# A change to a kernel

A Trainium2 kernel in raw Bass. Each change is traced through the code before it is run; then its result is given, and at the end why.

## The inputs

From the reference program:

~~~python
D_MODEL = 1024
BATCH = 1
SEQ = 256
DEPTH = 2
N_MIXERS = 2
N_ATTN_LAYERS = (DEPTH + 1) // 2
N_MLSTM_LAYERS = DEPTH // 2
DIL_CONFIGS = ((128, 1), (512, 4), (2048, 16))
N_GROUPS = len(DIL_CONFIGS)
ATTN_HEADS = 8
ATTN_HEAD_DIM = 128
ATTN_WIDTH = ATTN_HEADS * ATTN_HEAD_DIM
ATTN_IN_WIDTH = N_GROUPS * 3 * ATTN_WIDTH
ROT_DIM = ATTN_HEAD_DIM // 4
ROPE_THETA = 500000.0
BLOCK = 128
MLSTM_HEADS = 8
MLSTM_QK_DIM = D_MODEL // 2 // MLSTM_HEADS
MLSTM_V_DIM = D_MODEL // MLSTM_HEADS
QK_WIDTH = MLSTM_HEADS * MLSTM_QK_DIM
MLSTM_IN_WIDTH = 2 * QK_WIDTH + 2 * D_MODEL + 2 * MLSTM_HEADS
MLSTM_CHUNK = 64
CONV_WIDTH = 4
D_FF = -(-8 * D_MODEL // (3 * 256)) * 256
RMS_EPS = 1e-6
DEPTH_2 = 4
CTX_LEN = 256
GRID_W = 64
N_MIXERS_2 = 3
N_HEADS = 16
HEAD_DIM = D_MODEL // N_HEADS
ATTN_SCALE = HEAD_DIM ** -0.5
WIN_ROWS_MAX = 8
WIN_COLS = 16
RPB_ROWS = 2 * WIN_ROWS_MAX - 1
RPB_COLS = 2 * WIN_COLS - 1
CONF_KERNEL = 31
SHORT_KERNEL = 3
D_FF_2 = 4 * D_MODEL
def setup_inputs(seed=0):
    out = dict(first_inputs(seed))
    for name, value in second_inputs(seed + 1).items():
        if name != "x":
            out[name + "_2"] = value
    return out
def setup_inputs(seed=0):
    import zlib
    import numpy as np
    out = dict(_drawn_inputs(seed))
    spreads = {}
    factors = {'mlstm_ig_bias': 64.0}
    for name, (base, spread) in spreads.items():
        noise = np.random.default_rng([zlib.crc32(name.encode()), seed]).standard_normal(out[name].shape)
        drawn = base * np.exp(spread * noise) if base else spread * noise
        out[name] = jnp.asarray(drawn.astype(out[name].dtype))
    for name, factor in factors.items():
        out[name] = (out[name] * factor).astype(out[name].dtype)
    return out
~~~

## The kernel

This version passes the check below. Parts that the changes do not touch are left out, as marked.

~~~python
from contextlib import ExitStack
import numpy as np
import concourse.bass as bass
from concourse import mybir
F32 = mybir.dt.float32
F32R = mybir.dt.float32r
I32 = mybir.dt.int32
ALU = mybir.AluOpType
ACT = mybir.ActivationFunctionType
AX = mybir.AxisListType
P = 128
D = 1024
KT = 8
S = 256
# ... lines 15 to 25 left out
ROWS = [("attn_norm", 1), ("mlstm_norm", 1), ("mlstm_head_gain", 1), ("ffn_norm", 2), ("final_norm", 1),
# ... lines 27 to 29 left out
ROW = {}
NROW = 0
for _n, _k in ROWS:
    ROW[_n] = NROW
    NROW += _k
def const_layout():
    at, out = 0, {}
# ... lines 37 to 41 left out
def constants():
    lay, width = const_layout()
    c = np.zeros((P, width), np.float32)
    def put(name, a):
        a = np.asarray(a, np.float32)
        at = lay[name][0]
        c[:a.shape[0], at:at + a.shape[1]] = a
    fold = np.zeros((P, 2))
    for g in range(4):
        fold[32 * g, 0] = fold[32 * g + 1, 1] = 1.0
    put("fold", fold)
    put("ident", np.eye(P))
    put("ones", np.ones((P, P)))
    t = np.arange(S)
    masks = []
    for r, window in ((1, 128), (4, 128), (16, 128)):
        dist = t[:, None] - t[None, :]
        ok = (dist >= 0) & (dist % r == 0) & (dist // r <= window)
        masks.append(np.where(ok, 0.0, NEG))
    put("amask", np.concatenate([m[128:, :] for m in masks] + [m[:128, :128] for m in masks], axis=1))
    col = np.arange(64)
    start = np.clip(col - 8, 0, 48)
    ok = (col[None, :] >= start[:, None]) & (col[None, :] < start[:, None] + 16)
    nm = np.where(ok, 0.0, NEG)
    put("nmask", np.concatenate([nm, nm])[::-1])
    keep = t[:, None] <= t[None, :]
    mm = np.where(keep, 0.0, NEG)
    put("mmask", np.concatenate([mm[:128, :], mm[128:, 128:]], axis=1))
    rot = np.zeros((32, 32))
    for i in range(16):
        rot[16 + i, i] = -1.0
        rot[i, 16 + i] = 1.0
    put("rot", rot)
    put("freq", np.array(ROPE_FREQ + ROPE_FREQ, np.float32)[:, None])
    return c
class Step:
    def matmul(self, *a, **k):
        self.op = lambda e: e.matmul(*a, **k)
    def transpose(self, *a, **k):
        self.op = lambda e: e.transpose(*a, **k)
    def activation(self, *a, **k):
        self.op = lambda e: e.activation(*a, **k)
    def tensor_copy(self, *a, **k):
        self.op = lambda e: e.tensor_copy(*a, **k)
    def tensor_tensor(self, *a, **k):
        self.op = lambda e: e.tensor_tensor(*a, **k)
    def tensor_scalar(self, *a, **k):
        self.op = lambda e: e.tensor_scalar(*a, **k)
    def scalar_tensor_tensor(self, *a, **k):
        self.op = lambda e: e.scalar_tensor_tensor(*a, **k)
# ... lines 92 to 107 left out
class Queue:
    def __init__(self, sem, step=1):
        self.sem, self.n, self.ops, self.seen = sem, 0, [], {}
        self.total = 0
    def wait(self, deps):
        for d in flat(deps):
            sem, v = d
            if self.seen.get(sem.name, 0) < v:
                self.seen[sem.name] = v
                self.ops.append(lambda e, sem=sem, v=v: e.wait_ge(sem, v))
    def go(self, fn, *deps):
        self.wait(deps)
        self.ops.append(step(fn))
        self.total += 1
    def do(self, fn, *deps):
        self.wait(deps)
        self.n += 1
        sem, op = self.sem, step(fn)
        self.total += 1
        self.ops.append(lambda e: op(e).then_inc(sem, 1))
        return (sem, self.n)
    def dma(self, out, in_, sem, *deps):
        self.wait(deps)
        self.ops.append(lambda e: e.dma_start(out, in_).then_inc(sem, 16))
# ... lines 132 to 142 left out
HL = 2
NBANK = 6
def allocate(nc, ctx):
    m = Memory()
    lay, width = const_layout()
    def sb(name, shape, dt=F32, stack=ctx):
        return stack.enter_context(nc.sbuf_tensor(name, shape, dt))
    m.width = lay["amask"][0]
    m.cst = sb("cst", [P, m.width])
    m.PV = sb("PV", [P, KT, NROW])
# ... lines 153 to 157 left out
    m.gb = sb("gb", [8, 2])
    m.stat = sb("stat", [P, 64])
    m.X = sb("X", [P, KT, 512])
    m.raw = [sb(f"raw{i}", [P, 2048]) for i in range(RAW)]
    m.hi = [sb(f"hi{i}", [P, 2048], F32R) for i in range(HL)]
    m.lo = [sb(f"lo{i}", [P, 2048], F32R) for i in range(HL)]
    m.XN = sb("XN", [P, 2, KT, 512], F32R)
    m.SQ = sb("SQ", [P, 2, 512])
    m.SA = sb("SA", [P, 512])
    m.RS = sb("RS", [P, 512])
    m.TN = sb("TN", [P, 2, 512])
# ... lines 169 to 177 stand in the diff
        ("PT1", [P, 2, 3, 384], F32), ("RT", [32, 2, 512], F32))
    m.HF, m.SG = phase(("HF", [P, 2, 22, S], F32R), ("SG", [P, 2, 2, S], F32))
    m.CB, m.QKM, m.VM, m.SO, m.HS, m.WT, m.G8, m.AC, m.HT, m.SG1 = phase(
# ... lines 181 to 187 stand in the diff
        ("PT2", [P, 2, 4, S], F32))
    m.H2, m.RL = phase(("H2", [P, 2, 2, KT, 512], F32R), ("RL", [P, 4, 512], F32))
    m.U, m.CV, m.AB, m.SGM = phase(
        ("U", [P, KT, 2, 286], F32), ("CV", [P, KT, 512], F32), ("AB", [P, 2, 2, 512], F32),
# ... lines 192 to 201 stand in the diff
def program(m, T, units):
    pe, act, dve, pool = (Queue(m.sem[n]) for n in ("pe", "act", "dve", "pool"))
    sp = Queue(None)
    ps = m.ps
    bank_free = [None] * 8
    state = {"bank": 0, "unit": 0, "next": 0, "halved": 0, "last": 0, "pre": 0, "pace": 0.0, "credit": 0.0}
    order = []
    raw_free = [None] * RAW
    raw_count = [0] * RAW
    raw_known = set()
    hl_free = [None] * HL
    hl_slot = {}
    ready_at = {}
    background = []
    pend = []
    def cst(name, rows=P):
        at, w = m.lay[name]
        assert at < m.width
        return m.cst[0:rows, at:at + w]
    ident, ones = cst("ident"), cst("ones")
    def pv(name, k, i=0):
        r = ROW[name] + i
        return m.PV[:, k, r:r + 1]
    def bank():
        b = state["bank"]
# ... lines 227 to 233 stand in the diff
        raw_count[r] += 16
        sp.dma(m.raw[r][:, 0:n].rearrange("p (k n) -> p k n", k=kt), src, m.sem[f"raw{r}"], raw_free[r])
        landed = (m.sem[f"raw{r}"], raw_count[r])
        if whole:
            ready_at[j] = [landed]
            return
        h = state["halved"] % HL
        state["halved"] += 1
        hl_slot[j] = h
# ... lines 243 to 258 stand in the diff
        n = kt * cols
        if units is not None:
            assert units[j][1:] == (kt, cols, whole)
            if not whole:
                state["last"] = j
            held = sum(not units[i][3] for i in range(state["last"], state["next"]))
            while state["next"] < len(units):
# ... lines 266 to 272 stand in the diff
            return j, m.raw[j % RAW][:, 0:n].rearrange("p (k n) -> p k n", k=kt)
        h = hl_slot.get(j, 0)
        return j, m.hi[h][:, 0:n].rearrange("p (k n) -> p k n", k=kt), \
            m.lo[h][:, 0:n].rearrange("p (k n) -> p k n", k=kt)
    def ready(j, k, kt):
        if units is not None:
            pe.wait([ready_at[j][0 if k < (kt + 1) // 2 else -1]])
    def used(j, tok, whole=False):
        if whole:
            raw_free[j % RAW] = tok
            raw_known.add(j)
        else:
            hl_free[hl_slot.get(j, 0)] = tok
    def advance(n=1):
        for _ in range(n):
            if background and next(background[0], None) is None:
                background.pop(0)
    def flush():
        todo = list(pend)
        pend.clear()
        for f in todo:
            f()
    def weight(w, k0, kt, c0, cols):
        return w[k0:k0 + kt * P, c0:c0 + cols].rearrange("(k p) n -> p k n", p=P)
    def mm3(out, whi, wlo, xhi, xlo, first, last, signal=False):
        pairs = [(whi, xhi), (whi, xlo), (wlo, xhi)]
        tok = None
        for i, (a, b) in enumerate(pairs):
            f = (lambda e, a=a, b=b, i=i: e.matmul(out, a, b, start=first and i == 0, stop=last and i == 2))
            if (last or signal) and i == 2:
# ... lines 303 to 306 left out
    def beside():
        state["credit"] += state["pace"]
        n, state["pre"] = state["pre"], 0
        if n == 0 and state["credit"] >= 1:
            state["credit"] -= 1
            n = 1
        for _ in range(min(n, state["until"] - mod_next[0])):
            mod_unit()
    def linear(w, k0, kt, c0, cols, xhi, xlo, xtok, evac, adv=1, outer=False):
        j, hi, lo = take(weight(w, k0, kt, c0, cols), kt, cols)
        beside()
        n = xhi(0).shape[-1]
        tiles = list(range(cols // P))
        for group in ([tiles] if outer else [[t] for t in tiles]):
            banks = [bank() for _ in group]
            toks = [None] * len(group)
            for k in range(kt):
                pe.wait([xtok[k]])
# ... lines 325 to 334 left out
    def linear_tok(w, c0, cols, ntt, xtok, evac, adv=1):
        j, hi, lo = take(weight(w, 0, KT, c0, cols), KT, cols)
        beside()
        for t in range(ntt):
            b, acc = bank()
            acc = acc[:, 0:cols]
            for k in range(KT):
                pe.wait([xtok[k]])
# ... lines 343 to 354 left out
    stat = {"tok": None}
    NP = 6
    def sumsq(src, i, n, tok):
        buf = i % 2
        dst = m.SA[:, 0:n] if i == 0 else m.SQ[:, buf, 0:n]
        a = act.do(lambda e: e.activation(dst, src, ACT.Square), tok, sa_free[0] if i == 0 else sq_free[buf])
        if i == 0:
            stat["sa"] = a
            return
        if i < NP:
            stat["sa"] = pool.do(lambda e: e.tensor_tensor(m.SA[:, 0:n], m.SA[:, 0:n], dst, ALU.add), a, stat["sa"])
            sq_free[buf] = stat["sa"]
            return
        sa = stat["sa"]
        def later():
            if i == NP:
                sa_free[0] = pe.do(lambda e: e.matmul(ps[6][:, 0:n], ones, m.SA[:, 0:n], start=True, stop=False),
                                   sa, bank_free[6])
            stat["tok"] = pe.do(lambda e: e.matmul(ps[6][:, 0:n], ones, dst, start=False, stop=i == KT - 1), a)
            sq_free[buf] = stat["tok"]
        pend.append(later)
    def total(src, i, n, tok):
        def later():
            stat["tok"] = pe.do(lambda e: e.matmul(ps[6][:, 0:n], ones, src, start=i == 0, stop=i == KT - 1),
                                tok, bank_free[6] if i == 0 else None)
        pend.append(later)
    def rstd(n, count, out):
        t = act.do(lambda e: e.activation(out, ps[6][:, 0:n], ACT.Ln, bias=m.eps[:, 0:1], scale=1.0 / count),
                   stat["tok"], eps_tok, rs_free[0])
        bank_free[6] = t
        return act.do(lambda e: e.activation(out, out, ACT.Exp, scale=-0.5), t)
    rs_free = [None]
    tn_free = [None] * 2
    def halves(dst_hi, dst_lo, src, tok, free=None):
        a = act.do(lambda e: e.activation(dst_hi, src, ACT.Copy), tok, free)
        d = dve.do(lambda e: e.tensor_tensor(dst_lo, src, dst_hi.bitcast(F32), ALU.subtract), a, tok, free)
        return d
    def norm(n, gain, shift=None, fillers=2):
        flush()
        free = (m.sem["pe"], pe.n)
        r = rstd(n, D, m.RS[:, 0:n])
        streams = [(0, n)] if shift is None else [(s * S, (s + 1) * S) for s in range(n // S)]
        split = [None] * KT
        toks = [None] * KT
        for k in range(KT + 1):
            if k < KT:
                buf = k % 2
                hs = []
                for s, (a, b) in enumerate(streams):
# ... lines 404 to 406 left out
                    hi, tn = m.XN[:, 0, k, a:b], m.TN[:, buf, a:b]
# ... lines 408 to 414 left out
            if k:
# ... lines 416 to 418 left out
                for s, (a, b) in enumerate(streams):
                    hi, lo, tn = m.XN[:, 0, i, a:b], m.XN[:, 1, i, a:b], m.TN[:, buf, a:b]
# ... lines 421 to 431 left out
    def residual(j, n, gate, acc, tok, last):
        if gate is None:
            t = dve.do(lambda e: e.tensor_tensor(m.X[:, j, 0:n], acc, m.X[:, j, 0:n], ALU.add), tok)
        else:
            for s in range(n // S):
                t = dve.do(lambda e, s=s: e.scalar_tensor_tensor(
                    out=m.X[:, j, s * S:(s + 1) * S], in0=acc[:, s * S:(s + 1) * S], scalar=gate(j, s),
                    in1=m.X[:, j, s * S:(s + 1) * S], op0=ALU.mult, op1=ALU.add), tok)
        if last:
            sumsq(m.X[:, j, 0:n], j, n, t)
# ... lines 442 to 447 left out
    state["until"] = 48
    state["pace"] = 0.31
    marks = []
    def note(name):
        marks.append((name, pe.total))
    note("setup")
    ld = m.sem["ld"]
    nld = [0]
# ... lines 456 to 469 stand in the diff
    loaded = [(ld, nld[0]), consts]
# ... lines 471 to 490 stand in the diff
    mod_free = [None, None]
    mod_tok = [None] * 4
    gs_tok = [None] * 4
    def mod_unit():
        n = mod_next[0]
# ... lines 496 to 498 left out
        layer, c = n // 24, n % 24
        j, raw = take(weight(T["mod_w_2"][layer], 0, KT, c * 256, 256), KT, 256, True)
        b, acc = bank()
        if units is not None:
            pe.wait(ready_at[j])
        pe.wait([cond[0]])
        for k in range(KT):
            g = 32 * (k % 4)
            f = (lambda e: e.matmul(acc[g:g + 32, 0:256], m.sc[:, k, :], raw[:, k, :], start=k < 4, stop=k >= 4))
            if k < KT - 1:
                pe.go(f)
            else:
                tok = pe.do(f)
        used(j, tok, True)
# ... lines 513 to 518 stand in the diff
                q = pe.do(lambda e: e.matmul(ps[7][:, o:o + 2], m.macc[:, buf, i * P:(i + 1) * P], cst("fold"),
                                             start=True, stop=True),
                          t, consts, bank_free[7] if c == 0 else None)
            mod_free[buf] = q
            if c == 23:
                finish(layer, q)
        pend.append(later)
    def finish(layer, tok):
        r = ROW["mod_b_2"] + 6 * layer
        biased = []
        for i in range(6):
            bias = m.PV[:, :, r + i:r + i + 1].broadcast_to([P, KT, 2])
            biased.append(dve.do(lambda e: e.tensor_tensor(
                m.mod[:, layer, i * KT:(i + 1) * KT, :],
                ps[7][:, i * 16:(i + 1) * 16].rearrange("p (k s) -> p k s", s=2), bias, ALU.add), tok, pv_tok))
        bank_free[7] = biased
        for w, name in ((0, "norm1_g_2"), (1, "norm2_g_2")):
            i = 1 + 3 * w
            r = ROW[name] + layer
            gain = m.PV[:, :, r:r + 1].broadcast_to([P, KT, 2])
            t = dve.do(lambda e, w=w, i=i, gain=gain: e.scalar_tensor_tensor(
                out=m.gs[:, layer, w, :, :], in0=m.mod[:, layer, i * KT:(i + 1) * KT, :], scalar=1.0, in1=gain,
                op0=ALU.add, op1=ALU.mult), biased)
        mod_tok[layer] = t
    def modcol(layer, i):
        return lambda k, s: m.mod[:, layer, i * KT + k, s:s + 1]
    def fill(n):
        for _ in range(n):
            mod_unit()
            flush()
    def drain(n=0):
        while background:
            advance()
            if n:
                mod_unit()
# ... lines 554 to 559 stand in the diff
    sc_tok = act.do(lambda e: e.activation(m.sc[:, :, 0:2], m.PV[:, :, c0:c0 + 2], ACT.Silu), pv_tok, sc_zero)
    cond[0] = sc_tok
    A = m.ang
    arrived = (m.sem["pos"], 16)
    t = dve.do(lambda e: e.tensor_copy(A[:, 0, :], m.pos[:, :]), arrived)
    t = dve.do(lambda e: e.tensor_scalar(A[:, 1, :], A[:, 0, :], cst("freq", 32), None, ALU.mult), t, loaded)
    t = dve.do(lambda e: e.tensor_scalar(A[:, 2, :], A[:, 1, :], float(1.0 / (2.0 * np.pi)), ROUND,
                                         ALU.mult, ALU.add), t)
    t = dve.do(lambda e: e.tensor_scalar(A[:, 2, :], A[:, 2, :], ROUND, None, ALU.subtract), t)
    for part in (TWO_PI_A, TWO_PI_B, TWO_PI_C):
        t = dve.do(lambda e, part=part: e.scalar_tensor_tensor(
            out=A[:, 1, :], in0=A[:, 2, :], scalar=-part, in1=A[:, 1, :], op0=ALU.mult, op1=ALU.add), t)
    t = dve.do(lambda e: e.tensor_scalar(A[:, 1, :], A[:, 1, :], 3.1415925, -3.1415925, ALU.min, ALU.max), t)
    t = dve.do(lambda e: e.scalar_tensor_tensor(out=A[:, 3, :], in0=A[:, 1, :], scalar=-1.0, in1=A[:, 1, :],
                                                op0=ALU.mult, op1=ALU.max), t)
    t = dve.do(lambda e: e.tensor_scalar(A[:, 3, :], A[:, 3, :], -1.0, float(np.pi / 2), ALU.mult, ALU.add), t)
    act.do(lambda e: e.activation(m.rope[:, 0, :], A[:, 3, :], ACT.Sin), t)
    rope_tok = act.do(lambda e: e.activation(m.rope[:, 1, :], A[:, 1, :], ACT.Sin), t)
    tables(LNEXP)
    xhi, xlo = xn(0, S)
    w = T["attn_w_in"][0]
    scale = float(P) ** -0.5
# ... lines 582 to 586 left out
    def attend1(pair, qk_tok, v_tok):
        pbuf = pair % 2
        probs = {}
        def scores(h):
# ... lines 591 to 598 left out
            at = 0
            toks = []
            for n, part in enumerate(parts):
# ... lines 602 to 604 left out
                end = o + width
# ... lines 606 to 623 left out
        def turn(h):
# ... lines 625 to 658 left out
    for pair in range(4):
# ... lines 660 to 662 left out
        for g in range(3):
            for which in range(2):
# ... lines 665 to 672 left out
                def rotate(dst=dst, got=got, qk_tok=qk_tok):
# ... lines 674 to 686 left out
                    qk_tok.append(dve.do(lambda e: e.tensor_tensor(dst[0:32, :, :], dst[0:32, :, :], rt,
                                                                   ALU.add), t1, t2))
                pend.append(rotate)
            col = ((g * 3 + 2) * 8 + pair * 2) * P
            def evac(t, acc, tok):
                r = act.do(lambda e: e.activation(m.V1[:, pbuf, t, g, :], acc, ACT.Copy), tok, qk_free[pbuf])
                v_tok.append(r)
                return r
            linear_tok(w, col, 256, 2, xt, evac)
        flush()
        assert not background
        background.append(attend1(pair, qk_tok, v_tok))
    note("attn last")
# ... lines 700 to 703 left out
                return residual(c * 2 + t, n, gate, acc, tok, True)
            linear(wsrc, 0, KT, c * 256, 256, xh, xl, xtok, evac, outer=outer and c == 0)
    note("attn out")
    mh, ml = xn(S, 512)
    grow(mh, ml, otoks, S, None, T["attn_w_out"][0])
    def swiglu(layer):
# ... lines 710 to 716 stand in the diff
        tables(SILU)
        htok = [None] * 22
        note("ffn in")
        sg_free = [None] * 2
        sg_tok = {}
        for j in range(11):
# ... lines 723 to 726 left out
            def evac_u(t, acc, tok):
                buf = j % 2
                r = dve.do(lambda e: e.tensor_tensor(m.SG[:, buf, t, :], acc, m.SG[:, buf, t, :], ALU.mult),
                           tok, sg_tok[t])
                i = 2 * j + t
                htok[i] = halves(m.HF[:, 0, i, :], m.HF[:, 1, i, :], m.SG[:, buf, t, :], r)
                if t == 1:
                    sg_free[buf] = [htok[i - 1], htok[i]]
# ... lines 735 to 742 stand in the diff
            banks = [bank(), bank()]
            for part, (k0, kt) in enumerate(((0, 8), (8, 8), (16, 6))):
                j, hi, lo = take(weight(wo, k0 * P, kt, c * 256, 256), kt, 256)
                beside()
                for t in range(2):
                    acc = banks[t][1][:, 0:S]
                    for k in range(kt):
                        kk = k0 + k
                        pe.wait([htok[kk]])
                        ready(j, k, kt)
                        tok = mm3(acc, hi[:, k, t * P:(t + 1) * P], lo[:, k, t * P:(t + 1) * P],
                                  m.HF[:, 0, kk, :], m.HF[:, 1, kk, :], kk == 0, kk == 21, k == kt - 1)
                    if kk == 21:
                        if t == 0:
# ... lines 757 to 770 stand in the diff
    xhi, xlo = xn(0, S)
    w = T["mlstm_w_in"][0]
    pads = pool.do(lambda e: e.memset(m.CB[:, :, 0:3], 0.0), xt)
    one8 = pool.do(lambda e: e.memset(m.G8[:, 7, :], 1.0), xt)
    vone = pool.do(lambda e: e.memset(m.VM[:, :, :, P:P + 1], 1.0), xt)
    j, hi, lo = take(weight(w, 0, KT, 3072, 16), KT, 16)
    beside()
    gbanks = []
    for i in range(2):
        b, acc = bank()
        for k in range(KT):
            pe.wait([xt[k]])
            ready(j, k, KT)
            tok = mm3(acc[0:8, 0:S], hi[:, k, i * 8:i * 8 + 8], lo[:, k, i * 8:i * 8 + 8], xhi(k), xlo(k),
                      k == 0, k == KT - 1)
        gbanks.append((b, acc, tok))
# ... lines 787 to 789 left out
    z = dve.do(lambda e: e.tensor_scalar(G[:, 0, :], gbanks[1][1][0:8, 0:S], m.gb[:, 1:2], None, ALU.add),
               gbanks[1][2], loaded, xt[KT - 1])
    bank_free[gbanks[1][0]] = z
# ... lines 793 to 803 left out
    bank_free[gbanks[0][0]] = At
# ... lines 805 to 811 left out
        b, acc = bank()
# ... lines 813 to 820 left out
        bank_free[b] = [t, t2]
# ... lines 822 to 828 left out
    def cells():
# ... lines 830 to 854 left out
        def cell(h):
# ... lines 856 to 870 left out
            sq = [act.do(lambda e: e.activation(m.HT[:, buf, i, :], num[:, i, 0:P], ACT.Square,
                                                scale=st[:, 4 + i:5 + i], accum_out=st[:, 6 + i:7 + i]),
# ... lines 873 to 877 left out
            last = [act.do(lambda e: e.activation(m.HT[:, buf, i, :], num[:, i, 0:P], ACT.Copy,
                                                  scale=st[:, 10 + i:11 + i]), t, sq) for i in range(2)]
# ... lines 880 to 920 left out
            r = dve.do(lambda e: e.tensor_scalar(m.QKM[:, k, :], m.CB[:, k, 0:S], pv("mlstm_conv_w", k, 0),
                                                 pv("mlstm_conv_b", k), ALU.mult, ALU.add), got[t], pads)
# ... lines 923 to 956 left out
    background.append(cells())
# ... lines 958 to 965 left out
    grow(mh, ml, otoks, S, None, T["mlstm_w_out"][0])
    swiglu(1)
    fill(48 - mod_next[0])
    state["until"], state["pace"] = 96, 0.0
    note("between")
    flush()
    r = rstd(S, D, m.RS[:, 0:S])
    for k in range(KT):
# ... lines 974 to 980 stand in the diff
        note("na norm")
        xt = norm(512, lambda k, s: m.gs[:, layer, 0, k, s:s + 1], modcol(layer, 0))
        w = T["na_wqkv_2"][slot]
        start = xt[KT - 1]
        tbs = [m.sem["tb0"], m.sem["tb1"]]
        tb_tok = [None] * 16
        tb_free = [None, None]
        nmask = cst("nmask").unsqueeze(1).broadcast_to([P, 4, 64])
        zero = pool.do(lambda e: e.memset(m.TB[:, :, :, S:512], 0.0), xt)
        def table(i):
            pair, qb = i // 2, i % 2
            buf = i % 2
            rpb = T["na_rpb_2"]
            for hh in range(2):
                h = pair * 2 + hh
                for rr in range(2):
                    base = slot * 7440 + h * 465 + (rr + 6 - 2 * qb) * 31 - 48
                    src = bass.AP(tensor=rpb.tensor, offset=base, ap=[[1, 64], [31, 4], [1, 64]])
                    dst = m.TB[rr * 64:rr * 64 + 64, buf, hh, 0:S].rearrange("p (a c) -> p a c", a=4)
                    pool.dma(dst, src, tbs[buf], start, tb_free[buf])
# ... lines 1001 to 1014 left out
        def attend(group, qt, kt_, vt):
            gb = group % 2
# ... lines 1017 to 1073 left out
            def turn(buf, ready_, blocks, where):
                got = []
                for hh in range(2):
# ... lines 1077 to 1081 left out
                    src = acc[:, :].rearrange("p (k q) -> p k q", q=P)[:, :, ::-1]
# ... lines 1083 to 1135 left out
        for group in range(4):
            gb = group % 2
            qt, kt_, vt = [], [], []
            def evac_q(t, acc, tok):
                r = act.do(lambda e: e.activation(m.QB[:, gb, t, 0:n].rearrange("p (b q) -> p b q", q=P),
                                                  acc.rearrange("p (b q) -> p b q", q=P)[:, :, ::-1], ACT.Copy,
                                                  scale=0.125), tok, in_free[gb])
# ... lines 1143 to 1153 left out
            linear(w, 0, KT, group * 256, 256, xh, xl, xt, evac_q, adv=2, outer=group == 0)
            xh, xl = xn(0, 512)
            linear(w, 0, KT, 1024 + group * 256, 256, xh, xl, xt, evac_k, adv=2)
            linear_tok(w, 2048 + group * 256, 256, 4, xt, evac_v, adv=2)
            flush()
            drain()
            background.append(attend(group, qt, kt_, vt))
        note("na attn")
        drain(8 if layer == 0 else 0)
        note("na out")
        grow(lambda k: m.OB[:, 0, k, 0:n], lambda k: m.OB[:, 1, k, 0:n], otok, n, modcol(layer, 2),
             T["na_wo_2"][slot])
    tb_count = [0, 0]
    def conformer(layer):
        note("cv norm")
        xt = norm(512, lambda k, s: m.gs[:, layer, 0, k, s:s + 1], modcol(layer, 0))
        xh, xl = xn(0, 512)
        w = T["cv_w1_2"][0]
        note("cv w1")
        tables(SIGMOID)
        pads = [pool.do(lambda e, a=a: e.memset(m.U[:, :, :, a:a + 15], 0.0), xt[KT - 1]) for a in (0, 271)]
        ab_free = [None, None]
        cv_tok = [None] * KT
        ut = {}
        def convolve(engines, tiles):
            r = {}
            out = {k: m.CV[:, k, :].rearrange("p (s t) -> p s t", s=2) for k in tiles}
            for i in range(31):
                for q, k in zip(engines, tiles):
                    if i == 0:
                        r[k] = q.do(lambda e: e.tensor_scalar(out[k], m.U[:, k, :, 0:S], pv("cv_dw_2", k, 0),
                                                              pv("cv_dwb_2", k), ALU.mult, ALU.add), ut[k], pads)
                    else:
                        r[k] = q.do(lambda e: e.scalar_tensor_tensor(
                            out=out[k], in0=m.U[:, k, :, i:i + S], scalar=pv("cv_dw_2", k, i), in1=out[k],
                            op0=ALU.mult, op1=ALU.add), r[k])
                    if i == 30:
                        cv_tok[k] = r[k]
                        total(m.CV[:, k, :], k, 512, r[k])
                    if q is dve:
                        yield True
        for c in range(4):
            at = {}
            def evac_a(t, acc, tok):
                at[t] = act.do(lambda e: e.activation(m.AB[:, c % 2, t, :], acc, ACT.Identity,
                                                      bias=pv("cv_b1_2", 2 * c + t, 0)), tok, ab_free[c % 2])
                return at[t]
            def evac_g(t, acc, tok):
                k = 2 * c + t
                r = act.do(lambda e: e.activation(m.SGM[:, t, :], acc, ACT.Sigmoid,
                                                  bias=pv("cv_b1_2", k, 1)), tok, sg_free[t])
                u = dve.do(lambda e: e.tensor_tensor(
                    m.U[:, k, :, 15:271], m.AB[:, c % 2, t, :].rearrange("p (s t) -> p s t", s=2),
                    m.SGM[:, t, :].rearrange("p (s t) -> p s t", s=2), ALU.mult), r, at[t], pads)
                sg_free[t] = u
                if t == 1:
                    ab_free[c % 2] = u
                ut[k] = u
                return r
            if c == 0:
# ... lines 1214 to 1221 stand in the diff
        while mod_next[0] < 96:
            mod_unit()
            advance(3)
            flush()
        drain()
        tables(LNEXP)
        note("cv ln")
        r = act.do(lambda e: e.activation(m.RS[:, :], ps[6][:, :], ACT.Copy, scale=-1.0 / D), stat["tok"], rs_free[0])
        bank_free[6] = r
        for k in range(KT):
            cv_tok[k] = dve.do(lambda e: e.tensor_tensor(m.CV[:, k, :], m.CV[:, k, :], m.RS[:, :], ALU.add), r, cv_tok[k])
            sumsq(m.CV[:, k, :], k, 512, cv_tok[k])
        flush()
        rs_free[0] = cv_tok[KT - 1]
        r = rstd(512, D, m.RS[:, :])
        free = (m.sem["pe"], pe.n)
        toks = []
        for k in range(KT):
            t = dve.do(lambda e: e.scalar_tensor_tensor(out=m.CV[:, k, :], in0=m.CV[:, k, :], scalar=pv("cv_ln_g_2", k),
                                                        in1=m.RS[:, :], op0=ALU.mult, op1=ALU.mult), r, cv_tok[k])
            t = act.do(lambda e: e.activation(m.CV[:, k, :], m.CV[:, k, :], ACT.Silu, bias=pv("cv_ln_b_2", k)), t)
            toks.append(halves(m.XN[:, 0, k, :], m.XN[:, 1, k, :], m.CV[:, k, :], t, free))
        tables(LNEXP)
        rs_free[0] = toks[-1]
        gate = modcol(layer, 2)
        w2 = T["cv_w2_2"][0]
# ... lines 1248 to 1259 left out
    def shortconv(layer):
        note("sc norm")
        xt = norm(512, lambda k, s: m.gs[:, layer, 0, k, s:s + 1], modcol(layer, 0))
# ... lines 1263 to 1265 left out
        pads = [pool.do(lambda e, a=a: e.memset(m.UP[:, :, :, :, a:a + 1], 0.0), xt[KT - 1]) for a in (0, 257)]
# ... lines 1267 to 1294 left out
                r = dve.do(lambda e: e.tensor_scalar(out, m.UP[:, buf, t, :, 0:S], pv("sc_conv_2", k, 0), None,
                                                     ALU.mult), uft[t], pads, co_free[buf])
# ... lines 1297 to 1313 left out
    def mlp(layer, n):
        note("mlp norm")
        xt = norm(n, lambda k, s: m.gs[:, layer, 1, k, s:s + 1], modcol(layer, 3))
# ... lines 1317 to 1339 left out
        def down(q):
            buf = q % 2
            hh, hl = (lambda k: m.H2[:, buf, 0, k, 0:n]), (lambda k: m.H2[:, buf, 1, k, 0:n])
            for c in range(4):
# ... lines 1344 to 1346 left out
                linear(w2, q * D, KT, c * 256, 256, hh, hl, htok[q], evac)
# ... lines 1348 to 1355 left out
    mlp(1, 512)
    shortconv(2)
    mlp(2, 512)
    neighbourhood(3, 1, False)
    mlp(3, S)
# ... lines 1361 to 1379 stand in the diff
    with ExitStack() as ctx:
        m = allocate(nc, ctx)
        units, _ = program(m, T, None)
        _, q = program(m, T, units)
        block = ctx.enter_context(nc.Block())
        @block.sync
        def _(e):
            for f in q["sp"].ops:
                f(e)
        @block.tensor
        def _(e):
# ... lines 1391 to 1393 left out
        def _(e):
            for f in q["act"].ops:
                f(e)
        @block.vector
        def _(e):
            for f in q["dve"].ops:
                f(e)
        @block.gpsimd
# ... lines 1402 to 1427 stand in the diff
~~~

## The check

Each version is built for the chip and then run in the instruction-level simulator with its race detector on. The run must end, and the outputs must be finite and agree with the reference within bounds. A version can fail by a data race, a semaphore race, a deadlock, NaN or inf, wrong values, a read of memory that it has not written, or a refusal by the build. The simulator fills memory that was never written with NaN and refuses most reads of bytes that still belong to an earlier tile.

## Change 1, to the kernel above

~~~diff
--- before.py
+++ after.py
@@ -169,9 +169,8 @@
     def phase(*tensors):
         with ExitStack() as st:
             return [sb(n, s, d, st) for n, s, d in tensors]
-    m.amask, m.rope, m.rows, m.xin, m.pos, m.ang = phase(
-        ("amask", [P, 1152], F32), ("rope", [32, 2, S], F32), ("rows", [P, D], F32), ("xin", [P, 2, D], F32),
-        ("pos", [32, S], I32), ("ang", [32, 4, S], F32))
+    m.amask, m.rope, m.pos, m.ang = phase(
+        ("amask", [P, 1152], F32), ("rope", [32, 2, S], F32), ("pos", [32, S], I32), ("ang", [32, 4, S], F32))
     _, _, m.QK, m.V1, m.PB, m.PT1, m.RT = phase(
         ("amask_", [P, 1152], F32), ("rope_", [32, 2, S], F32),
         ("QK", [P, 2, 3, 2, 2, S], F32), ("V1", [P, 2, 2, 3, 256], F32), ("PB", [P, 2, 1152], F32),
@@ -181,7 +180,6 @@
         ("CB", [P, KT, 260], F32), ("QKM", [P, KT, S], F32), ("VM", [P, 2, 8, P + 1], F32), ("SO", [P, KT, S], F32),
         ("HS", [P, 2, S], F32), ("WT", [P, 2, 384], F32), ("G8", [8, 8, S], F32),
         ("AC", [P, 2, 2, 8], F32), ("HT", [P, 2, 2, P], F32), ("SG1", [P, 2, S], F32))
-    _, _, m.cin = phase(("HF_", [P, 2, 22, S], F32), ("SG_", [P, 2, 2, S], F32), ("cin", [P, 2, D], F32))
     m.QB, m.KB, m.VB, m.OB, m.TB, m.PB2, m.PT2 = phase(
         ("QB", [P, 2, 2, 512], F32), ("KB", [P, 2, 2, 512], F32), ("VB", [P, 2, 4, 256], F32),
         ("OB", [P, 2, KT, 512], F32R), ("TB", [P, 2, 2, 512], F32), ("PB2", [P, 2, 2, 512], F32),
@@ -192,10 +190,9 @@
         ("SGM", [P, 2, 512], F32))
     m.YH, m.CG, m.UP, m.CO = phase(
         ("YH", [P, 2, KT, 512], F32R), ("CG", [P, 2, 2, 512], F32), ("UP", [P, 2, 2, 2, 258], F32), ("CO", [P, 2, 2, 512], F32))
-    m.FO, = phase(("FO", [P, 2, D], F32),)
     m.ps = [ctx.enter_context(nc.psum_tensor(f"ps{i}", [P, 512], F32)) for i in range(8)]
     m.sem = {n: ctx.enter_context(nc.semaphore(f"s_{n}"))
-             for n in ["pe", "act", "dve", "pool", "ld", "x", "ci", "pos", "cst", "tb0", "tb1", "out"]
+             for n in ["pe", "act", "dve", "pool", "ld", "x", "pv", "ci", "pos", "cst", "tb0", "tb1", "out"]
              + [f"raw{i}" for i in range(RAW)]}
     m.lay = lay
     return m
@@ -227,7 +224,7 @@
         state["bank"] = (b + 1) % NBANK
         pe.wait([bank_free[b]])
         return b, ps[b]
-    def bring(j):
+    def bring(j, late):
         src, kt, cols, whole = units[j]
         r = j % RAW
         n = kt * cols
@@ -243,16 +240,23 @@
         raw, hi, lo = m.raw[r], m.hi[h], m.lo[h]
         cuts = [0, (kt + 1) // 2 * cols, n]
         ready_at[j] = []
-        free = []
-        for a, b in zip(cuts, cuts[1:]):
-            t = act.do(lambda e: e.activation(hi[:, a:b], raw[:, a:b], ACT.Copy), landed, hl_free[h])
-            d = dve.do(lambda e: e.tensor_tensor(lo[:, a:b], raw[:, a:b], hi[:, a:b].bitcast(F32), ALU.subtract),
-                       landed, t, hl_free[h])
-            ready_at[j].append(d)
-            free += [t, d]
-        raw_free[r] = free
-        raw_known.add(j)
+        def split():
+            free = []
+            for a, b in zip(cuts, cuts[1:]):
+                t = act.do(lambda e: e.activation(hi[:, a:b], raw[:, a:b], ACT.Copy), landed, hl_free[h])
+                d = dve.do(lambda e: e.tensor_tensor(lo[:, a:b], raw[:, a:b], hi[:, a:b].bitcast(F32), ALU.subtract),
+                           landed, t, hl_free[h])
+                ready_at[j].append(d)
+                free += [t, d]
+            raw_free[r] = free
+            raw_known.add(j)
+        late.append(split)
+    late = []
+    def splits():
+        while late:
+            late.pop(0)()
     def take(src, kt, cols, whole=False):
+        splits()
         j = state["unit"]
         state["unit"] += 1
         order.append((src, kt, cols, whole))
@@ -266,7 +270,9 @@
                 i = state["next"]
                 if i > j and (held + (not units[i][3]) > HL or (i >= RAW and i - RAW not in raw_known)):
                     break
-                bring(i)
+                bring(i, late)
+                if not whole:
+                    splits()
                 held += not units[i][3]
                 state["next"] += 1
         if whole:
@@ -456,14 +462,10 @@
     def load(out, in_, q=act):
         q.dma(out, in_, ld)
         nld[0] += 16
-    sp.dma(m.xin[:, :, :], T["x"][0].rearrange("(t p) d -> p t d", p=P), m.sem["x"])
+    sp.dma(m.X[:, :, 0:S], T["x"], m.sem["x"])
     sp.dma(m.cst[:, :], T["consts"][:, 0:m.width], m.sem["cst"])
-    for name, k in ROWS:
-        src = T[name]
-        r = ROW[name]
-        load(m.rows[r:r + k, :], src)
-    load(m.gb[:, 0:1], T["mlstm_ig_bias"].rearrange("a h -> h a"))
-    load(m.gb[:, 1:2], T["mlstm_fg_bias"].rearrange("a h -> h a"))
+    sp.dma(m.PV[:, :, :], T["params"], m.sem["pv"])
+    load(m.gb[:, :], T["gate_bias"])
     load(m.amask[:, :], T["consts"][:, m.width:m.width + 1152])
     sp.dma(m.pos[:, :], T["positions"].broadcast_to([32, S]), m.sem["pos"])
     consts = (m.sem["cst"], 16)
@@ -471,20 +473,8 @@
     x_in, c_in = (m.sem["x"], 16), (m.sem["ci"], 16)
     eps_tok = dve.do(lambda e: e.memset(m.eps[:, :], 1e-6))
     for j in range(KT):
-        b, acc = bank()
-        for t in range(2):
-            tok = pe.do(lambda e: e.transpose(acc[:, t * P:(t + 1) * P], m.xin[:, t, j * P:(j + 1) * P], ident),
-                        x_in, consts)
-        t = dve.do(lambda e: e.tensor_copy(m.X[:, j, 0:S], acc[:, 0:S]), tok)
-        bank_free[b] = t
-        sumsq(m.X[:, j, 0:S], j, S, t)
-    pv_tok = None
-    for k in range(KT):
-        b, acc = bank()
-        t = pe.do(lambda e: e.transpose(acc[:, 0:NROW], m.rows[0:NROW, k * P:(k + 1) * P], ident[0:NROW, 0:NROW]),
-                  loaded)
-        pv_tok = dve.do(lambda e: e.tensor_copy(m.PV[:, k, :], acc[:, 0:NROW]), t)
-        bank_free[b] = pv_tok
+        sumsq(m.X[:, j, 0:S], j, S, x_in)
+    pv_tok = (m.sem["pv"], 16)
     c0 = ROW["c_2"]
     sc_zero = dve.do(lambda e: e.memset(m.sc[:, :, :], 0.0))
     flush()
@@ -513,6 +503,7 @@
         buf = n % 2
         t = act.do(lambda e: e.activation(m.macc[:, buf, :], acc[:, 0:256], ACT.Copy), tok, mod_free[buf])
         bank_free[b] = t
+        splits()
         def later():
             for i in range(2):
                 o = (2 * c + i) * 2
@@ -554,6 +545,7 @@
                 n -= 1
             flush()
     note("attn norm")
+    dve.wait([pv_tok, x_in])
     tables(LNEXP)
     xt = norm(S, lambda k, s: pv("attn_norm", k))
     tables(SILU)
@@ -710,7 +702,7 @@
         note("ffn")
         xt = norm(S, lambda k, s: pv("ffn_norm", k, layer))
         if layer == 1:
-            pool.dma(m.cin[:, :, :], T["ctx_2"][0].rearrange("(t p) d -> p t d", p=P), m.sem["ci"], xt)
+            pool.dma(m.X[:, :, S:512], T["ctx_2"], m.sem["ci"], xt)
         xhi, xlo = xn(0, S)
         w = T["ffn_w_in"][layer]
         wo = T["ffn_w_out"][layer]
@@ -735,8 +727,6 @@
                 return r
             linear(w, 0, KT, j * 256, 256, xhi, xlo, xt, evac_g, outer=j == 0)
             linear(w, 0, KT, DFF + j * 256, 256, xhi, xlo, xt, evac_u)
-            if layer == 1 and j == 4:
-                background.append(enter_ctx())
         tables(LNEXP)
         note("ffn out")
         for c in range(4):
@@ -757,14 +747,6 @@
                             flush()
                         bank_free[banks[t][0]] = residual(c * 2 + t, S, None, acc, tok, True)
                 used(j, tok)
-    def enter_ctx():
-        for j in range(KT):
-            b, acc = bank()
-            for t in range(2):
-                tok = pe.do(lambda e: e.transpose(acc[:, t * P:(t + 1) * P], m.cin[:, t, j * P:(j + 1) * P], ident),
-                            c_in, consts)
-            bank_free[b] = dve.do(lambda e: e.tensor_copy(m.X[:, j, S:512], acc[:, 0:S]), tok)
-            yield True
     swiglu(0)
     note("mlstm")
     xt = norm(S, lambda k, s: pv("mlstm_norm", k))
@@ -974,7 +956,7 @@
         t = dve.do(lambda e: e.scalar_tensor_tensor(out=m.X[:, k, 0:S], in0=m.X[:, k, 0:S],
                                                     scalar=pv("final_norm", k), in1=m.RS[:, 0:S],
                                                     op0=ALU.mult, op1=ALU.mult), r)
-        sumsq(m.X[:, k, :], k, 512, t)
+        sumsq(m.X[:, k, :], k, 512, [t, c_in])
     rs_free[0] = t
     def neighbourhood(layer, slot, ctx_out):
         n = 512 if ctx_out else S
@@ -1214,8 +1196,8 @@
                 sg_free = [None, None]
             linear(w, 0, KT, c * 256, 256, xh, xl, xt, evac_a, adv=5, outer=c == 0)
             linear(w, 0, KT, 1024 + c * 256, 256, xh, xl, xt, evac_g, adv=5)
-            background.append(convolve((dve, dve), (2 * c, 2 * c + 1)))
-            for _ in range(12):
+            background.append(convolve((dve, pool if c < 2 else dve), (2 * c, 2 * c + 1)))
+            for _ in range((4, 6, 8, 10)[c]):
                 mod_unit()
                 advance(3)
                 flush()
@@ -1361,19 +1343,14 @@
     note("final")
     flush()
     r = rstd(S, D, m.RS[:, 0:S])
-    fo = []
     for k in range(KT):
-        buf = k % 2
         t = dve.do(lambda e: e.scalar_tensor_tensor(out=m.X[:, k, 0:S], in0=m.X[:, k, 0:S], scalar=pv("final_g_2", k),
                                                     in1=m.RS[:, 0:S], op0=ALU.mult, op1=ALU.mult), r)
-        b, acc = bank()
-        for i in range(2):
-            tok = pe.do(lambda e, i=i: e.transpose(acc[:, i * P:(i + 1) * P], m.X[:, k, i * P:(i + 1) * P], ident), t)
-        t = act.do(lambda e: e.activation(m.FO[:, :, k * P:(k + 1) * P],
-                                          acc[:, 0:S].rearrange("p (i d) -> p i d", i=2), ACT.Copy), tok)
-        bank_free[b] = t
-    sp.dma(T["out"][0].rearrange("(t p) d -> p t d", p=P), m.FO[:, :, :], m.sem["out"], t)
-    sp.wait([(m.sem["out"], 16)])
+        half, end = divmod(k, KT // 2)
+        if end == KT // 2 - 1:
+            at = half * KT // 2
+            sp.dma(T["out"][:, at:k + 1, :], m.X[:, at:k + 1, 0:S], m.sem["out"], t)
+    sp.wait([(m.sem["out"], 32)])
     note("end")
     return order, {"marks": marks, "pe": pe, "act": act, "dve": dve, "pool": pool, "sp": sp}
 def build(nc, T):
@@ -1402,26 +1379,26 @@
         def _(e):
             for f in q["pool"].ops:
                 f(e)
-_INS = ["x", "positions", "attn_norm", "attn_w_in", "attn_w_out", "mlstm_norm", "mlstm_w_in", "mlstm_conv_w",
-        "mlstm_conv_b", "mlstm_ig_bias", "mlstm_fg_bias", "mlstm_head_gain", "mlstm_w_out", "ffn_norm", "ffn_w_in",
-        "ffn_w_out", "final_norm", "c_2", "ctx_2", "c_ctx_2", "mod_w_2", "mod_b_2", "norm1_g_2", "norm2_g_2",
-        "mlp_w1_2", "mlp_w2_2", "na_wqkv_2", "na_wo_2", "na_rpb_2", "cv_w1_2", "cv_b1_2", "cv_dw_2", "cv_dwb_2",
-        "cv_ln_g_2", "cv_ln_b_2", "cv_w2_2", "cv_b2_2", "sc_win_2", "sc_conv_2", "sc_wout_2", "final_g_2"]
-_AS_ROWS = {name: k for name, k in ROWS}
+_INS = ["positions", "attn_w_in", "attn_w_out", "mlstm_w_in", "mlstm_w_out", "ffn_w_in", "ffn_w_out", "mod_w_2",
+        "mlp_w1_2", "mlp_w2_2", "na_wqkv_2", "na_wo_2", "na_rpb_2", "cv_w1_2", "cv_w2_2", "sc_win_2", "sc_wout_2"]
+def feature_major(a):
+    return np.ascontiguousarray(np.asarray(a).reshape(-1, KT, P).transpose(2, 1, 0))
+def lay_out(inputs):
+    arrays = {name: np.ascontiguousarray(inputs[name]) for name in _INS}
+    arrays["x"] = feature_major(inputs["x"])
+    arrays["ctx_2"] = feature_major(inputs["ctx_2"])
+    arrays["params"] = feature_major(np.concatenate([np.asarray(inputs[n]).reshape(k, D) for n, k in ROWS]))
+    arrays["gate_bias"] = np.ascontiguousarray(np.concatenate([inputs["mlstm_ig_bias"], inputs["mlstm_fg_bias"]]).T)
+    arrays["consts"] = constants()
+    return arrays
 def kernel(**inputs):
     import concourse.bacc as _bacc
     from concourse.bass_utils import run_bass_kernel_spmd as _run
     nc = _bacc.Bacc("TRN2", target_bir_lowering=False, num_devices=1)
-    arrays, T = {}, {}
-    for name in _INS:
-        a = np.ascontiguousarray(inputs[name])
-        if name in _AS_ROWS:
-            a = a.reshape(_AS_ROWS[name], D)
-        arrays[f"in_{name}"] = a
-        T[name] = nc.dram_tensor(f"in_{name}", a.shape, mybir.dt.from_np(a.dtype), kind="ExternalInput").ap()
-    arrays["in_consts"] = constants()
-    T["consts"] = nc.dram_tensor("in_consts", arrays["in_consts"].shape, F32, kind="ExternalInput").ap()
-    T["out"] = nc.dram_tensor("out_0", (1, S, D), F32, kind="ExternalOutput").ap()
+    arrays = lay_out(inputs)
+    T = {n: nc.dram_tensor(f"in_{n}", a.shape, mybir.dt.from_np(a.dtype), kind="ExternalInput").ap()
+         for n, a in arrays.items()}
+    T["out"] = nc.dram_tensor("out_0", (P, KT, S), F32, kind="ExternalOutput").ap()
     build(nc, T)
-    r = _run(nc, [arrays], core_ids=[0])
-    return r.results[0]["out_0"]
+    r = _run(nc, [{f"in_{n}": a for n, a in arrays.items()}], core_ids=[0])
+    return np.ascontiguousarray(r.results[0]["out_0"].transpose(2, 1, 0)).reshape(1, S, D)
~~~

### Trace

1. The diff, hunk by hunk.
 - `phase(...)`: `rows`, `xin`, `cin` and `FO` go; `pos` and `ang` move to lower addresses in their phase. A semaphore `pv` is added.
 - `bring`/`take`/`mod_unit`: the ACT and DVE split of a raw weight becomes a closure in `late`, run by `splits()`.
 - Setup: `x` is loaded straight into `m.X[:, :, 0:S]` and parameters into `m.PV`; gate biases come in one DMA. All 16 iterations of PE transposes are removed.
 - "attn norm": `dve.wait([pv_tok, x_in])` is added.
 - `swiglu(1)`: ctx goes by DMA into `m.X[:, :, S:512]`; `enter_ctx` is removed; the final-norm `sumsq` waits `[t, c_in]`.
 - `convolve`: the second tile goes to `pool` for c < 2; mod counts become 4, 6, 8, 10.
 - Final: no transposes, two DMAs of `m.X`, a wait of 32.
 - Host: `feature_major`, `lay_out`, a new output shape.

2. Host shapes. `x` is (1,256,1024), reshaped to (256,8,128) and transposed to (128,8,256), which matches `m.X[:, :, 0:S]`. `params` is (NROW,8,128) turned into (128,8,NROW), matching `PV`, in the order of `ROWS`, so `ROW` indices hold. `gate_bias` is (2,8).T = (8,2), with column 0 the input gate as before. The output (128,8,256) transposed to (256,8,128) and reshaped gives feature k*128+p. These agree.

3. Late splits. Could `ready_at[j][0]` be read while the list is empty? A non-whole `take` runs `splits()` at its start and after each `bring`; a whole `take` leaves closures in `late`, and `mod_unit` calls `splits()` right after its `macc` copy. No `ready` call lies between. For `raw_free`, a unit i > j is refused when `i - RAW not in raw_known`, and a pending split has not yet added its unit, so a stale `raw_free` is not used. `hl_slot[j]` is set before the split. Every token named has already been emitted, so no cycle can form from the move. This closes.

4. Setup, with the waits that left with the removed blocks. The old loop's `pe.do(... transpose(... ident), x_in, consts)` placed on the PE queue both `x_in` and `(m.sem["cst"], 16)`; the second loop placed `loaded`, which also contains `consts`. Since `Queue.wait` appends a `wait_ge` to the queue's own list, every later PE instruction was behind that wait. In the new code neither loop exists. Who now makes PE wait for `cst`?

5. Run the new setup. `sp.dma(m.X[:, :, 0:S], T["x"], m.sem["x"])` is issued, then `sp.dma(m.cst[:, :], T["consts"][:, 0:m.width], m.sem["cst"])`. The loop calls `sumsq(m.X[:, j, 0:S], j, S, x_in)` for j = 0..7.
 - j = 0: ACT Square into `SA` after `x` reaches 16.
 - j = 1..5: ACT Square into `SQ[j % 2]`, then a Pool add into `SA`.
 - j = 6: ACT Square into `SQ[0]`; a `later` is appended to `pend`.
 - j = 7: the same with `SQ[1]`.
 
 `flush()` then emits, on PE, `e.matmul(ps[6][:, 0:n], ones, m.SA[:, 0:n], start=True, stop=False)` with dependencies `sa, bank_free[6]`, that is, the Pool token of j = 5 and None. Next come two matmuls with `ones` and `dst`, with dependency `a` only.

6. `ones` is `cst("ones")`, a slice of `m.cst`, whose only printed writer is the second SP DMA. Its completion is `consts`. Is it reached transitively? ACT waited `x` = 16 for these Squares and issued its own `load` DMAs without waiting for them. Pool waited ACT tokens. The DVE memsets of `eps` and `sc` carry no wait. None of these holds `cst` = 16. The printed span from the setup loads through `flush()` contains no other PE instruction or wait. The waits on `consts` elsewhere come later, among them `mod_unit`'s fold matmul, and `loaded` in the rope angles on DVE.

7. Could the queue order of the two SP DMAs supply the order, `x` before `cst`? That is the wrong direction, and the Trainium skill's DMA page says two DMAs through the same engine are not ordered and that only the completion semaphore at its full count shows that data has landed. So PE's read of `ones` and the DMA's write of `m.cst` are ordered by nothing: three matmuls, the first PE instructions of the program. In time, ACT must square seven tiles and Pool add five after `x` lands, so the constants have probably arrived; the values may even be right. The missing order remains on every schedule.

8. PV. The direct readers are DVE, behind `dve.wait([pv_tok, x_in])`; ACT's `sc` Silu, with `pv_tok`; `finish`, with `pv_tok`; and Pool in `convolve`, behind `ut[k]`, a DVE token later than that wait. No gap is visible.

9. `pos` and `ang`. They now lie at offsets 0 to 5120 after `rope`, under the first half of `QK`, which pair 0 writes; formerly they lay from 12288, under the second half. ACT's `Sin` reads `A[:, 3]` and `A[:, 1]`. The evacuation lines are left out, so nothing is concluded.

10. ctx. The `pool.dma` writes columns 256 to 511 of `X`, which no printed line touches before the 512-wide `sumsq`, and that waits `c_in` = 16. Later DVE readers follow ACT through `r`. Closed by `[t, c_in]`.

11. Convolution. For c < 2 the generator emits DVE tile 2c, yields, then Pool tile 2c+1; at i = 30 the totals are appended as 2c then 2c+1, so `start` at 0 and `stop` at 7 stay in order. Pool steps wait for their own `r[k]`. The CV normalization waits `cv_tok[k]`. The loop `while mod_next[0] < 96` makes up the mod units that 28 fewer-paced calls leave, and `drain()` finishes the generators. All operands are in SBUF; whether the builder takes `scalar_tensor_tensor` on GpSimd the Trainium skill does not say.

12. Output. k = 3 sends `out[:, 0:4, :]` and k = 7 sends `out[:, 4:8, :]`, each after the DVE token of that k. Two increments of 16 meet the wait of 32.

13. Weighing. The certain fault is the first: the opening `ones` matmuls lost the `consts` wait that left with the transposes. It is met at the start of the run, ahead of the open questions in steps 9 and 11. Since the constants probably land before PE gets there, uninitialised reads or NaN are less likely than a report of an unordered DMA write and PE read on `m.cst`. The forecast is a data race.

Verdict before the run: it fails with a data race (chance of passing: 4 in 100).

### Result

The version was refused by the build.

~~~text
ValueError: I-30077: Engine Pool is invalid for TensorScalarPtr instruction. Must be DVE. A scalar_tensor_tensor runs only on the Vector engine (DVE), and the compiler refuses the program. Use nc.vector.scalar_tensor_tensor
  line 1378, in build: @block.gpsimd
  line 1381, in _: f(e)
  line 127, in <lambda>: self.ops.append(lambda e: op(e).then_inc(sem, 1))
  line 91, in <lambda>: self.op = lambda e: e.scalar_tensor_tensor(*a, **k)
~~~

## Trying a fix

The message refuses a `scalar_tensor_tensor`, named TensorScalarPtr, on Engine Pool and demands DVE. Its lines 1378 and 1381 replay the Pool queue; 127 is in `do`, 91 in `Step`. The changed `convolve((dve, pool if c < 2 else dve), ...)` gives Pool tiles 1 and 3. Each starts with a `tensor_scalar` and then queues 30 `scalar_tensor_tensor` calls, 60 in all. Step 11 left this question open. Those calls need DVE; splitting each into Pool operations would need scratch space and more dependencies, so only this engine choice goes back. The other printed Pool operations are not this kind. Step 4 found a separate fault: PE lost its wait on `loaded`. The flushed `ones` matmuls need `consts`, so `pe.wait(loaded)` restores it.

~~~diff
--- before.py
+++ after.py
@@ -476,4 +476,5 @@
         sumsq(m.X[:, j, 0:S], j, S, x_in)
     pv_tok = (m.sem["pv"], 16)
+    pe.wait(loaded)
     c0 = ROW["c_2"]
     sc_zero = dve.do(lambda e: e.memset(m.sc[:, :, :], 0.0))
@@ -1197,5 +1198,5 @@
             linear(w, 0, KT, c * 256, 256, xh, xl, xt, evac_a, adv=5, outer=c == 0)
             linear(w, 0, KT, 1024 + c * 256, 256, xh, xl, xt, evac_g, adv=5)
-            background.append(convolve((dve, pool if c < 2 else dve), (2 * c, 2 * c + 1)))
+            background.append(convolve((dve, dve), (2 * c, 2 * c + 1)))
             for _ in range((4, 6, 8, 10)[c]):
                 mod_unit()
~~~

No printed `scalar_tensor_tensor` remains on Pool. Both tiles run on DVE as before, with 62 yields per pair; the shorter mod counts are made up by the later loop, and `drain()` ends the generators. PE now waits for the constants before its first matmul; those loads depend on nothing from PE, so no deadlock arises. Left-out readers of `PV` and the overlap of `ang` with `QK` remain the main risks. Chance of passing: 82 in 100.

The patched version passed the check.

The run confirms that the build accepts both tiles on `dve` and that the check passes, though not on a chip. The patch cures the refusal but gives up the Pool share of the convolution. `pe.wait(loaded)` orders the `ones` matmuls after `consts`; it also waits for `ld`, as PE did before, which those matmuls do not need. No run tested that line alone.

## Why change 1 failed

The rule comes from the message: the build takes a `scalar_tensor_tensor` on the Vector engine alone. Before the change the pair was `(dve, dve)`, so the same call was legal. `Queue.do` only stores a lambda, and both runs of `program` finish, so the refusal comes only when the stored Pool list is replayed.

On a chip. The build refuses this version, so no program exists and nothing reaches a chip.

The trace in hindsight. Step 11 reached the very place and left it open: "whether the builder takes `scalar_tensor_tensor` on GpSimd". Step 13 gave the question little weight. The printed code gave a warning: every printed `scalar_tensor_tensor` call of the earlier kernel that names its queue goes to `dve`, while the printed Pool compute is `memset` and `tensor_tensor`. A refusal by the build also comes before any race that the simulator could report, so the ranking in step 13 was wrong in order too.

Step 7 miscounts: the first `ones` matmul waits for six squares, of tiles 0 to 5, not seven. Step 8's list of direct `PV` readers is incomplete: ACT also reads it as a bias in `evac_a`, in `evac_g` and in the Silu with `cv_ln_b_2`. All three are queued on ACT after the wait for `pv_tok` at the `sc` Silu, so no gap follows from them.

The 28 in step 11 is the new number of trips of the mod loop, 4 + 6 + 8 + 10; before the change it ran 4 × 12 = 48, so 20 trips fall away.

The race of steps 4 to 7, the first `ones` matmuls on PE without a wait for `consts`, was never reached in the failing version. No run showed the race itself.

To carry over. When a change moves an instruction to another engine's queue, check that this engine accepts that instruction, and settle this before weighing races, because a build refusal comes first; here `scalar_tensor_tensor` was legal only on DVE.
